# A change to a kernel

A Trainium2 kernel in Tile. Each change is traced through the code before it is run; then its result is given, and at the end why.

## The inputs

From the reference program:

~~~python
D_MODEL = 1024
BATCH = 1
SEQ = 256
DEPTH = 2
N_MIXERS = 2
N_A_LAYERS = (DEPTH + 1) // 2
N_B_LAYERS = DEPTH // 2
HGRN_EXPAND = 128
HGRN_HEADS = D_MODEL // HGRN_EXPAND
HGRN_FDIM = HGRN_HEADS * HGRN_EXPAND
HGRN_IDIM = D_MODEL // HGRN_HEADS
HGRN_CHUNK = 64
ATTN_HEADS = 8
ATTN_HEAD_DIM = D_MODEL // ATTN_HEADS
MOBA_BLOCK = 256
MOBA_TOPK = 3
MOBA_QCHUNK = 32
REL_BUCKETS = 32
REL_MAX_DISTANCE = 1024
D_FF = -(-(8 * D_MODEL) // (3 * 256)) * 256
RMS_EPS = 1e-6
kernel_name = "hgrn2_moba_interleaved_hybrid"
_drawn_inputs = setup_inputs
def setup_inputs(seed: int = 0) -> dict:
    key = jax.random.key(seed)
    ks = jax.random.split(key, 14)
    nrm = lambda k, shape, fan_in: jax.random.normal(k, shape, jnp.float32) * (fan_in ** -0.5)
    gain = lambda k, shape: 1.0 + 0.02 * jax.random.normal(k, shape, jnp.float32)
    return {
        "x": jax.random.normal(ks[0], (BATCH, SEQ, D_MODEL), jnp.float32),
        "norm_mix": gain(ks[1], (DEPTH, D_MODEL)),
        "norm_ffn": gain(ks[2], (DEPTH, D_MODEL)),
        "hgrn_w_in": nrm(ks[3], (N_A_LAYERS, D_MODEL, 2 * HGRN_FDIM + 2 * D_MODEL), D_MODEL),
        "hgrn_lb_logits": 1.0 + 0.1 * jax.random.normal(ks[4], (N_A_LAYERS + 1, HGRN_FDIM), jnp.float32),
        "hgrn_out_norm": gain(ks[5], (N_A_LAYERS, D_MODEL)),
        "hgrn_w_out": nrm(ks[6], (N_A_LAYERS, D_MODEL, D_MODEL), D_MODEL),
        "moba_w_in": nrm(ks[7], (N_B_LAYERS, D_MODEL, 3 * D_MODEL), D_MODEL),
        "moba_w_out": nrm(ks[8], (N_B_LAYERS, D_MODEL, D_MODEL), D_MODEL),
        "rel_bias_table": 0.5 * jax.random.normal(ks[9], (REL_BUCKETS, ATTN_HEADS), jnp.float32),
        "ffn_w13": nrm(ks[10], (DEPTH, D_MODEL, 2 * D_FF), D_MODEL),
        "ffn_w2": nrm(ks[11], (DEPTH, D_FF, D_MODEL), D_FF),
        "final_norm": gain(ks[12], (D_MODEL,)),
    }
def setup_inputs(seed=0):
    import zlib
    import numpy as np
    out = dict(_drawn_inputs(seed))
    spreads = {}
    factors = {'norm_mix': 3.82,
     'norm_ffn': 2.915,
     'hgrn_lb_logits': 6.041,
     'hgrn_out_norm': 4.554,
     'final_norm': 2.883}
    for name, (base, spread) in spreads.items():
        noise = np.random.default_rng([zlib.crc32(name.encode()), seed]).standard_normal(out[name].shape)
        drawn = base * np.exp(spread * noise) if base else spread * noise
        out[name] = __import__('jax').numpy.asarray(drawn.astype(out[name].dtype))
    for name, factor in factors.items():
        out[name] = (out[name] * factor).astype(out[name].dtype)
    return out
~~~

## The kernel

This version passes the check below. Parts that the changes do not touch are left out, as marked.

~~~python
from contextlib import ExitStack
import concourse.bass as bass
import concourse.tile as tile
from concourse import mybir
from concourse._compat import with_exitstack
from concourse.masks import make_identity
FT = mybir.dt.float32
FR = mybir.dt.float32r
I32 = mybir.dt.int32
U8 = mybir.dt.uint8
AF = mybir.ActivationFunctionType
OP = mybir.AluOpType
P = 128
S = 256
D = 1024
DFF = 2816
NH = 8
KT = D // P
FTN = DFF // P
EPS = 1e-6
SCALE = float(P) ** -0.5
MASKED = -1.0e30
MAGIC = 0x5F3759DF
CHUNK = 1024
SUB = 1024
FIRST = (512, 512, 512, 512)
LEVELS = (1, 2, 4, 8, 16)
BUCKET_STARTS = tuple(range(17)) + (21, 27, 35, 46, 59, 77, 99, 128, 166, 216)
def weight_plan():
    plan = []
    def token_major(name, c0):
        for k in range(KT - 2):
            for nh in range(2):
                plan.append((name, 0, k, c0 + 512 * nh, 512))
        for nh in range(2):
            for k in (KT - 2, KT - 1):
                plan.append((name, 0, k, c0 + 512 * nh, 512))
    def column(name, layer, c0, ks=range(KT)):
        for k in ks:
            plan.append((name, layer, k, c0, P))
    def rows(name, layer, k):
        for j in range(KT):
            plan.append((name, layer, k, P * j, P))
    def last_rows(name, layer, nk):
        for j in range(KT):
            column(name, layer, P * j, (nk - 2, nk - 1))
    def all_rows(name):
        for k in range(KT - 2):
            rows(name, 0, k)
        last_rows(name, 0, KT)
    def ffn(layer):
        for k in range(KT - 2):
            for j in range(4):
                plan.append(("ffn_w13", layer, k, P * j, P))
                plan.append(("ffn_w13", layer, k, DFF + P * j, P))
        for j in range(4):
            for half in range(2):
                column("ffn_w13", layer, half * DFF + P * j, (KT - 2, KT - 1))
        def w2(k):
            if layer == 0:
                rows("ffn_w2", layer, k)
            else:
                for nh in range(2):
                    plan.append(("ffn_w2", layer, k, 512 * nh, 512))
        for j in range(4, FTN):
            column("ffn_w13", layer, P * j)
            column("ffn_w13", layer, DFF + P * j)
            w2(j - 4)
        for k in range(FTN - 4, FTN - 2):
            w2(k)
        if layer == 0:
            last_rows("ffn_w2", layer, FTN)
        else:
            w2(FTN - 2)
            w2(FTN - 1)
    token_major("hgrn_w_in", 2 * D)
    for h in range(NH):
        column("hgrn_w_in", 0, D + P * h)
        column("hgrn_w_in", 0, P * h)
        column("hgrn_w_in", 0, 3 * D + P * h)
    all_rows("hgrn_w_out")
    ffn(0)
    token_major("moba_w_in", 2 * D)
    for h in range(NH):
        column("moba_w_in", 0, P * h)
        column("moba_w_in", 0, D + P * h)
    all_rows("moba_w_out")
    ffn(1)
    return plan
NCOLS = sum(p[4] for p in weight_plan())
NCHUNK = NCOLS // CHUNK
assert NCHUNK * CHUNK == NCOLS
class Buf:
    def __init__(self, ring):
        self.ring, self.tile, self.readers, self.writers, self.held = ring, None, [], [], False
    def __getitem__(self, i):
        return self.tile[i]
class Ring:
    def __init__(self, make, bufs):
        self.make, self.bufs, self.past = make, bufs, []
    def new(self, held=False):
        b = Buf(self)
        b.held = held
        return b
class Op:
    __slots__ = ("eng", "cost", "fn", "deps", "alloc", "due", "seq", "end", "nbytes", "early")
class Order:
    LAT = 130.0
    WINDOW = 450.0
    EARLY = 1500.0
    def __init__(self):
        self.clock = {"V": 0.0, "A": 0.0, "G": 0.0, "S": 0.0}
        self.now = 0.0
        self.tile = 0.0
        self.dma = 0.0
        self.wait = {"V": [], "A": [], "G": [], "S": [], "T": []}
        self.seq = 0
    def op(self, eng, cost, fn, reads=(), writes=(), alloc=(), due=0.0, nbytes=0, early=None):
        o = Op()
        o.early = self.EARLY if early is None else early
        o.eng, o.cost, o.fn, o.alloc, o.nbytes = eng, cost, fn, tuple(alloc), nbytes
        o.due, o.end, o.seq = self.tile + due, None, self.seq
        self.seq += 1
        deps = []
        for b in reads:
            deps += b.writers
        for b in writes:
            deps += b.readers
        o.deps = [d for d in dict.fromkeys(deps)]
        for b in reads:
            b.readers.append(o)
        for b in tuple(writes) + o.alloc:
            b.writers.append(o)
        self.wait[eng].append(o)
        return o
    def free_at(self, ring):
        if len(ring.past) < ring.bufs:
            return 0.0
        b = ring.past[-ring.bufs]
        if b.held:
            return None
        t = 0.0
        for u in b.readers + b.writers:
            if u.end is None:
                return None
            t = max(t, u.end)
        return t
    def ready(self, o):
        t = 0.0
        for d in o.deps:
            if d.end is None:
                return None
            t = max(t, d.end)
        for b in o.alloc:
            f = self.free_at(b.ring)
            if f is None:
                return None
            t = max(t, f)
        return t + self.LAT
# ... lines 160 to 175 left out
    def pick(self, eng, limit):
        best = None
        for o in self.wait[eng]:
            if best is not None and (o.due, o.seq) > (best[0].due, best[0].seq):
                continue
            t = self.ready(o)
            if t is not None and t <= limit - (o.early if eng == "T" else 0.0):
                best = (o, t)
        return best
# ... lines 185 to 200 left out
        for _ in range(20000):
# ... lines 202 to 212 left out
        raise RuntimeError([(o.eng, o.due, o.fn) for w in self.wait.values() for o in w][:20])
    def written(self, *bufs):
        def cond():
            t = 0.0
            for b in bufs:
                if not b.writers:
                    return None
                for w in b.writers:
                    if w.end is None:
                        return None
                    t = max(t, w.end)
            return t + self.LAT
        self.need(cond)
    def main(self, cost, tiles=0.0):
        self.now += cost
        self.tile += tiles
    def flush(self):
        while any(self.wait.values()):
            self.pump()
            self.now += 25.0
def cv(n, fast=False):
    return ((n / 2 if fast else n) + 66) / 0.96
def ca(n, ptr=0):
    return n / 1.2 + 93 + 93 * ptr
def cg(n):
    return 150 + 2.1 * n
def ct(n):
    return 4 * max(n, P) / 2.4 + 3
MM = 109.2
@with_exitstack
def hybrid_trunk(ctx: ExitStack, tc: tile.TileContext, wts, xT, par, gfin, tab, onehot, masks, out):
    nc = tc.nc
    V, A, G, T = nc.vector, nc.scalar, nc.gpsimd, nc.tensor
    ctx.enter_context(tc.manual_schedule())
    sb = ctx.enter_context(tc.tile_pool(name="sb", bufs=1))
    ps = ctx.enter_context(tc.tile_pool(name="ps", bufs=4, space=bass.MemoryType.PSUM))
    dr = ctx.enter_context(tc.tile_pool(name="dr", bufs=1, space=bass.MemoryType.DRAM))
    od = Order()
    rings = {}
    def ring(tag, shape, bufs, dt=FT):
        if tag not in rings:
            rings[tag] = Ring(lambda: sb.tile(shape, dt, name=tag, tag=tag, bufs=bufs), bufs)
        return rings[tag]
    def new(tag, shape, bufs=1, dt=FT, held=False):
        return ring(tag, shape, bufs, dt).new(held)
    def alias(tag, other, shape, dt=FT):
        o = rings[other]
        wide = [P, S + 48] if other in ("q1", "k1") else shape
        rings[tag] = Ring(lambda: sb.tile(wide, dt, name=tag, tag=other, bufs=o.bufs)[:, :shape[1]], o.bufs)
        rings[tag].past = o.past
    def lay_out():
        sb.tile([P, 96], FT, name="lead")
        for t in ("whi", "wlo"):
            ring(t, [P, SUB], NSUB, FR).make()
        sb.tile([P, 48], FT, name="gap")
# ... lines 268 to 270 left out
        for part in "qk":
            sb.tile([P, 16], FT, name=f"gap{part}1")
            rings[f"{part}1"] = Ring(lambda part=part: sb.tile([P, S + 48], FT, name=f"{part}1", tag=f"{part}1",
                                                              bufs=2)[:, :S], 2)
            rings[f"{part}1"].make()
            sb.tile([P, 16], FT, name=f"gap{part}2")
# ... lines 277 to 279 left out
    def fixed(tag, shape, dt=FT):
        b = new(tag, shape, 1, dt)
        b.tile = b.ring.make()
        return b
    for g in "AB":
        rings["ps" + g] = Ring(lambda g=g: ps.tile([P, 512], FT, name="ps" + g, tag=g, bufs=4), 4)
    def bank(g, held=False):
        return rings["ps" + g].new(held)
    def main_bank(g):
        b = bank(g, held=True)
        r = b.ring
        od.need(lambda: od.free_at(r))
        b.tile = r.make()
        r.past.append(b)
        return b
    class Mark:
        def __init__(self, end):
            self.end = end
    def wrote(b):
        b.writers = [Mark(od.now)]
    plan = weight_plan()
    RAW, NSUB = 6, 6
# ... lines 302 to 308 left out
    ws = {"piece": 0, "sub": 0, "col": 0, "made": 0}
# ... lines 310 to 326 left out
                od.op("V", cv(n, True), lambda h=h, r=r, n=n: V.tensor_copy(h[:, :n], r[:, :n]), reads=[r], alloc=[h],
                      due=due - 10)
# ... lines 329 to 331 left out
            od.op("V", cv(n), lambda h=h, lo=lo, r=r, o=o, n=n: V.tensor_tensor(
                lo[:, :n], r[:, o:o + n], h[:, :n].bitcast(FT), op=OP.subtract), reads=[r, h], alloc=[lo], due=due + .01)
            ws["made"] += 1
    class Piece:
        def __init__(self, i, c, n):
            self.i, self.c, self.n = i, c, n
        @property
        def hi(self):
            od.written(hi_b[self.i])
            return hi_b[self.i][:, self.c:self.c + self.n]
        @property
        def lo(self):
            od.written(lo_b[self.i])
            return lo_b[self.i][:, self.c:self.c + self.n]
    keep = {"from": None}
    def piece(name, layer, k, c0, n):
        assert plan[ws["piece"]] == (name, layer, k, c0, n), (plan[ws["piece"]], (name, layer, k, c0, n))
        ws["piece"] += 1
        if ws["col"] == subs[ws["sub"]][2]:
            ws["sub"] += 1
            ws["col"] = 0
            if keep["from"] is None:
                free_subs(ws["sub"])
        i, c = ws["sub"], ws["col"]
        make_subs(i + NSUB + 4)
        ws["col"] += n
        return Piece(i, c, n)
    def free_subs(upto):
        for j in range(max(0, upto - 12), upto):
            if hi_b[j].held:
                hi_b[j].held = lo_b[j].held = False
                hi_b[j].readers.append(Mark(od.now))
                lo_b[j].readers.append(Mark(od.now))
    def mm(o, a, b, start=False, stop=False):
        T.matmul(o, a, b, start=start, stop=stop, skip_group_check=True)
    class X:
        def __init__(self, tag, k, bufs=2):
            self.h = new(f"{tag}h{k}", [P, S], bufs, FR, held=True)
            self.l = new(f"{tag}l{k}", [P, S], bufs, FR, held=True)
        @property
        def hi(self):
            od.written(self.h)
            return self.h.tile
        @property
        def lo(self):
            od.written(self.l)
            return self.l.tile
        def free(self):
            for b in (self.h, self.l):
                b.held = False
                b.readers.append(Mark(od.now))
    def mm_w(o, w, x, start=False, stop=False):
        mm(o, w.hi, x.hi, start=start)
        od.main(MM)
        mm(o, w.lo, x.hi)
        od.main(MM)
        mm(o, w.hi, x.lo, stop=stop)
        od.main(MM, 1)
        od.pump()
    def mm_x(o, x, w, tt, start=False, stop=False, cost=2 * MM, tiles=2.0):
        c = slice(tt * P, tt * P + P)
        mm(o, x.hi[:, c], w.hi, start=start)
        od.main(cost, tiles / 3)
        mm(o, x.hi[:, c], w.lo)
        od.main(cost, tiles / 3)
        od.pump()
        mm(o, x.lo[:, c], w.hi, stop=stop)
        od.main(cost, tiles / 3)
        od.pump()
    warm = sb.tile([P, 1], FT, name="warm")
    V.memset(warm, 0.0)
    A.activation(warm, warm, AF.Copy)
    ones = sb.tile([P, 1], FT, name="ones")
    V.memset(ones, 1.0)
    mhalf = sb.tile([P, 2], FT, name="mhalf")
    V.memset(mhalf, -0.5)
    ident = sb.tile([P, P], FT, name="ident")
    make_identity(nc, ident)
    wb = main_bank("A")
    for _ in range(8):
        mm(wb[:, :P], ident, ident, start=True, stop=True)
    wb.held = False
    od.clock["A"] = 2900.0
    od.now = 1000.0
    pv = fixed("pv", [P, 8, KT])
    od.op("S", 60, lambda: A.dma_start(pv.tile, par), writes=[pv], nbytes=32768, due=-100)
    hT = sb.tile([P, KT, S], FT, name="hT")
# ... lines 419 to 423 left out
    NMK = 2 * P + 64 * 2 * len(LEVELS)
# ... lines 425 to 427 left out
    od.op("S", 60, lambda: nc.sync.dma_start(mk.tile, masks), writes=[mk], nbytes=NMK * P, due=65)
# ... lines 429 to 431 left out
    od.op("S", 60, lambda: nc.sync.dma_start(oh.tile, onehot), writes=[oh], nbytes=60000, due=100)
    od.op("S", 60, lambda: nc.sync.dma_start(tb[:32, :], tab), writes=[tb], nbytes=4000, due=100)
    gain = lambda i: pv[:, i, :]
    def split_x(x, k, g, due):
        hi, lo, h = x[k].h, x[k].l, hb[k]
        od.op("A", ca(S, 1), lambda: A.activation(hi.tile, hT[:, k, :], AF.Copy, scale=gain(g)[:, k:k + 1]),
              reads=[h, pv], alloc=[hi], due=due)
        od.op("V", 396, lambda: V.scalar_tensor_tensor(lo.tile, hT[:, k, :], gain(g)[:, k:k + 1], hi.tile.bitcast(FT),
                                                       op0=OP.mult, op1=OP.subtract),
              reads=[h, pv, hi], alloc=[lo], due=due + .1)
    class Stats:
        def __init__(self):
            self.acc = None
        def add(self, fn, n, bs, due):
            if self.acc is None:
                self.acc = a = new("sqacc", [P, 512], 2)
                od.op("A", ca(n), lambda: A.activation(a[:, :n], fn(), AF.Square), reads=bs, alloc=[a], due=due)
            else:
                a = self.acc
                s = new("sq", [P, 512], 2)
                od.op("A", ca(n), lambda: A.activation(s[:, :n], fn(), AF.Square), reads=bs, alloc=[s], due=due)
                od.op("V", cv(n), lambda: V.tensor_tensor(a[:, :n], a[:, :n], s[:, :n], op=OP.add),
                      reads=[s, a], writes=[a], due=due)
        def add_half(self, i, fn, bs, due):
            c = slice(i % 2 * S, i % 2 * S + S)
            if i % 2 == 0:
                self.part = new(*(("sqacc", [P, 512], 2) if self.acc is None else ("sq", [P, 512], 2)))
            s = self.part
            od.op("A", ca(S), lambda: A.activation(s[:, c], fn(), AF.Square), reads=bs if i % 2 == 0 else [*bs, s],
                  due=due, **(dict(alloc=[s]) if i % 2 == 0 else dict(writes=[s])))
            if i % 2 and self.acc is None:
                self.acc = s
            elif i % 2:
                a = self.acc
                od.op("V", cv(512), lambda: V.tensor_tensor(a.tile, a.tile, s.tile, op=OP.add), reads=[s, a], writes=[a],
                      due=due)
        def finish(self, g, due):
            a = self.acc
            b = bank(g)
            od.op("V", cv(S), lambda: V.tensor_tensor(a[:, :S], a[:, :S], a[:, S:], op=OP.add), reads=[a], writes=[a],
                  due=due)
            def sums():
                for tt in range(2):
                    mm(b[:, tt:tt + 1], a[:, tt * P:tt * P + P], ones, start=(tt == 0), stop=True)
            od.op("T", 430, sums, reads=[a], alloc=[b], due=due, early=700.0)
            v = new("nv", [P, 2], 2)
            od.op("V", 80, lambda: V.tensor_scalar(v.tile, b[:, :2], 1.0 / D, EPS, op0=OP.mult, op1=OP.add),
                  reads=[b], alloc=[v], due=due - 40)
            self.col = y = new("ny", [P, 2], 4)
            od.op("G", 500, lambda: G.tensor_tensor(y.tile, v.tile, mhalf, op=OP.pow), reads=[v], alloc=[y], due=due)
            c = bank(g)
            def spread():
                for tt in range(2):
                    T.transpose(c[:, tt * P:tt * P + P], y[:, tt:tt + 1].to_broadcast([P, P]), ident)
            od.op("T", 220, spread, reads=[y], alloc=[c], due=due, early=700.0)
            self.row = r = new("rrow", [P, S], 2)
            od.op("A", ca(S), lambda: A.activation(r.tile, c[:, :S], AF.Copy), reads=[c], alloc=[r], due=due - 40)
    def residual(i, b, x, g, stats, row, due):
        h2 = hT[:, 2 * i:2 * i + 2, :]
        flat = lambda: b[:, :].rearrange("p (j t) -> p j t", j=2)
        if row is not None:
            t = new("yt", [P, 2, S], 2)
            od.op("V", cv(512), lambda: V.tensor_tensor(t.tile, flat(), row.tile.unsqueeze(1).to_broadcast([P, 2, S]),
                                                        op=OP.mult), reads=[b, row], alloc=[t], due=due)
            od.op("V", cv(512), lambda: V.tensor_tensor(h2, t.tile, h2, op=OP.add), reads=[t], writes=hb[2 * i:2 * i + 2], due=due)
        else:
            od.op("V", cv(512), lambda: V.tensor_tensor(h2, flat(), h2, op=OP.add), reads=[b], writes=hb[2 * i:2 * i + 2], due=due)
        for k in (2 * i, 2 * i + 1):
            split_x(x, k, g, due)
        stats.add(lambda: h2.rearrange("p j t -> p (j t)"), 512, hb[2 * i:2 * i + 2], due + 8)
    def out_rows(name, layer, k, us, banks, nk, done):
        if k == nk - 2:
            return
        ks = (k - 1, k) if k == nk - 1 else (k,)
        for j in range(KT):
            b, s = banks[j // 2], (j % 2) * S
            for kk in ks:
                mm_w(b[:, s:s + S], piece(name, layer, kk, P * j, P), us[kk], start=(kk == 0 and j % 2 == 0),
                     stop=(kk == nk - 1))
            if k == nk - 1 and j % 2:
                wrote(b)
                done(j // 2)
                b.held = False
        for kk in ks:
            us[kk].free()
    def token_major(name, c0, x, g, evac):
        banks = [[main_bank(g) for _ in range(2)] for _ in range(2)]
        for k in range(KT - 2):
            for nh in range(2):
                w = piece(name, 0, k, c0 + 512 * nh, 512)
                for tt in range(2):
                    mm_x(banks[nh][tt][:, :], x[k], w, tt, start=(k == 0))
        for nh in range(2):
            keep["from"] = ws["sub"]
            w = [piece(name, 0, k, c0 + 512 * nh, 512) for k in (KT - 2, KT - 1)]
            for tt in range(2):
                b = banks[nh][tt]
                for n, k in enumerate((KT - 2, KT - 1)):
                    mm_x(b[:, :], x[k], w[n], tt, stop=(n == 1))
                wrote(b)
                evac(nh, tt, b)
                b.held = False
            keep["from"] = None
            free_subs(ws["sub"])
    def feature_major(name, layer, c0, x, g):
        b = main_bank(g)
        for k in range(KT):
            mm_w(b[:, :S], piece(name, layer, k, c0, P), x[k], start=(k == 0), stop=(k == KT - 1))
        wrote(b)
        b.held = False
        return b
    st0 = Stats()
    x0 = {k: X("x", k) for k in range(KT)}
    for k in range(KT):
        split_x(x0, k, 0, 8 * k - 5)
    for i in range(4):
        st0.add(lambda i=i: hT[:, 2 * i:2 * i + 2, :].rearrange("p j t -> p (j t)"), 512, hb[2 * i:2 * i + 2], 16 + 8 * i)
    st0.finish("A", 15)
    lbm, le, lb, oml = (fixed(n, [P, KT]) if n != "le" else fixed(n, [P, 2, KT]) for n in ("lbm", "le", "lb", "oml"))
    od.op("V", 80, lambda: V.tensor_tensor(lbm.tile, gain(5), gain(6), op=OP.max), reads=[pv], writes=[lbm], due=12)
    for i in range(2):
        od.op("V", 80, lambda i=i: V.tensor_tensor(le[:, i], gain(5 + i), lbm.tile, op=OP.subtract), reads=[lbm],
              writes=[le], due=12)
    od.op("A", 110, lambda: A.activation(le.tile, le.tile, AF.Exp), reads=[le], writes=[le], due=12)
    od.op("V", 80, lambda: V.tensor_tensor(lbm.tile, le[:, 0], le[:, 1], op=OP.add), reads=[le], writes=[lbm], due=30)
    od.op("V", 120, lambda: V.reciprocal(lbm.tile, lbm.tile), reads=[lbm], writes=[lbm], due=30)
    od.op("V", 80, lambda: V.tensor_tensor(lb.tile, le[:, 0], lbm.tile, op=OP.mult), reads=[le, lbm], writes=[lb], due=30)
    od.op("V", 80, lambda: V.tensor_scalar(oml.tile, lb.tile, -1.0, 1.0, op0=OP.mult, op1=OP.add), reads=[lb],
          writes=[oml], due=30)
    xs = {k: X("x", k) for k in range(KT)}
    def scaled_x(k):
        f = new("xsf", [P, S], 3)
        hi, lo = xs[k].h, xs[k].l
        due = 72 + 1.5 * k
        od.op("V", 396, lambda: V.scalar_tensor_tensor(f.tile, hT[:, k, :], gain(0)[:, k:k + 1], st0.row.tile,
                                                       op0=OP.mult, op1=OP.mult), reads=[st0.row, hb[k]],
              alloc=[f], due=due)
        od.op("A", ca(S), lambda: A.activation(hi.tile, f.tile, AF.Copy), reads=[f], alloc=[hi], due=due)
        od.op("V", cv(S), lambda: V.tensor_tensor(lo.tile, f.tile, hi.tile.bitcast(FT), op=OP.subtract),
              reads=[f, hi], alloc=[lo], due=due)
    for k in range(KT):
        scaled_x(k)
    ii = new("ii", [P, 2, D])
    ii.tile = ii.ring.make()
    ii.ring.past.append(ii)
    def evac_i(nh, tt, b):
        od.op("A", ca(512, 1), lambda: A.activation(ii[:, tt, 512 * nh:512 * nh + 512], b[:, :], AF.Copy,
                                                    scale=st0.col[:, tt:tt + 1]),
              reads=[b, st0.col], writes=[ii], due=4)
    token_major("hgrn_w_in", 2 * D, x0, "B", evac_i)
    pms = [fixed(f"pm{i}", [P, 3, P]) for i in range(2)]
    for t in pms:
        od.op("G", 300, lambda t=t: G.memset(t.tile, 0.0), writes=[t], due=0)
    us = {}
    sto = Stats()
    def normed(h, b, due):
        if h:
            return b, lambda: b[:, :S]
        t = new("xsf", [P, S], 3)
        od.op("V", cv(S), lambda: V.tensor_tensor(t.tile, b[:, :S], st0.row.tile, op=OP.mult), reads=[b, st0.row],
              alloc=[t], due=due)
        return t, lambda: t.tile
    class Core:
        def __init__(self, h):
            self.h = h
            self.f = new("ff", [P, S], 2)
            self.so = new("so", [P, S], 3)
            self.Q = {m: new(f"q{m}", [P, S], 2) for m in (1, 2, 4, 8, 16, 32, 64)}
            self.K = {m: new(f"k{m}", [P, S], 2) for m in (1, 2, 4, 8, 16, 32, 64)}
            self.tot = {1: self.f}
        def forget(self, b):
            h, f = self.h, self.f
            b, src = normed(h, b, 6)
            sg = new("sgf", [P, S], 2)
            od.op("A", ca(S), lambda: A.activation(sg.tile, src(), AF.Sigmoid), reads=[b], alloc=[sg], due=6)
            od.op("A", ca(S, 2), lambda: A.activation(f.tile, sg.tile, AF.Identity, scale=oml[:, h:h + 1],
                                                      bias=lb[:, h:h + 1]), reads=[sg, oml, lb], alloc=[f], due=6)
            k1 = self.K[1]
            od.op("A", ca(S), lambda: A.activation(k1.tile, f.tile, AF.Identity, scale=-1.0, bias=1.0), reads=[f],
                  alloc=[k1], due=7)
            for m in (1, 2, 4, 8, 16, 32):
                a, t = self.tot[m], new(f"tot{2 * m}", [P, S // (2 * m)], 2)
                self.tot[2 * m] = t
                def prod(a=a, t=t):
                    v = a.tile.rearrange("p (b z) -> p b z", z=2)
                    G.tensor_tensor(t.tile, v[:, :, 0], v[:, :, 1], op=OP.mult)
                od.op("G", cg(S // (2 * m)), prod, reads=[a], alloc=[t], due=8)
        def query(self, b):
            f, q1 = self.f, self.Q[1]
            b, src = normed(self.h, b, 6)
            sg = new("sgq", [P, S], 3)
            self.mov = mov = new("mov", [P, 2, 192], 2)
            two = lambda t: t.rearrange("p (a t) -> p a t", a=2)
            od.op("A", ca(S), lambda: A.activation(sg.tile, src(), AF.Sigmoid), reads=[b], alloc=[sg], due=6)
            od.op("V", cv(S), lambda: V.tensor_tensor(mov[:, :, :P], two(src()), two(sg.tile), op=OP.mult),
                  reads=[b, sg], alloc=[mov], due=6)
            od.op("V", cv(S), lambda: V.tensor_tensor(two(q1.tile), mov[:, :, :P], two(f.tile), op=OP.mult),
                  reads=[mov, f], alloc=[q1], due=7)
            od.op("A", ca(P), lambda: A.activation(
                mov[:, :, P:], q1.tile.rearrange("p (a t z) -> p a t z", a=2, z=2)[:, :, :, 1], AF.Copy),
                reads=[q1], writes=[mov], due=8)
            for n, m in enumerate((1, 2, 4, 8, 16, 32, 64)):
                self.step(m, 9 + 3 * n)
            self.scores(30)
        def gate(self, b):
            so = self.so
            b, src = normed(self.h, b, 12)
            od.op("A", ca(S), lambda: A.activation(so.tile, src(), AF.Sigmoid), reads=[b], alloc=[so], due=12)
        def step(self, m, due):
            Q, K, tot = self.Q, self.K, self.tot[m]
            nb = S // (2 * m)
            if m < 64:
                q, qn, k, kn = Q[m], Q[2 * m], K[m], K[2 * m]
                v4 = lambda t: t.tile.rearrange("p (b z m) -> p b z m", z=2, m=m)
                bc = lambda z: tot.tile.rearrange("p (b z) -> p b z", z=2)[:, :, z:z + 1].to_broadcast([P, nb, m])
                od.op("V", cv(P), lambda: V.tensor_tensor(v4(qn)[:, :, 1], v4(q)[:, :, 1], bc(0), op=OP.mult),
                      reads=[q, tot], alloc=[qn], due=due)
                od.op("V", cv(P), lambda: V.tensor_tensor(v4(kn)[:, :, 0], v4(k)[:, :, 0], bc(1), op=OP.mult),
                      reads=[k, tot], alloc=[kn], due=due)
                o = od.op("A", ca(P), lambda: A.activation(v4(qn)[:, :, 0], v4(q)[:, :, 0], AF.Copy), reads=[q],
                          writes=[qn], due=due + .1)
                o.deps.append(qn.writers[0])
                o = od.op("A", ca(P), lambda: A.activation(v4(kn)[:, :, 1], v4(k)[:, :, 1], AF.Copy), reads=[k],
                          writes=[kn], due=due + .1)
                o.deps.append(kn.writers[0])
                if m == 32:
                    v2 = lambda t: t.tile.rearrange("p (a x) -> p a x", a=2)
                    od.op("A", ca(64), lambda: A.activation(v2(k)[:, :, 96:128], v2(kn)[:, :, 0:32], AF.Copy), reads=[kn],
                          writes=[k], due=due + .2)
                    od.op("A", ca(P), lambda: A.activation(
                        q.tile.rearrange("p (a y z x) -> p a y z x", a=2, y=2, z=2)[:, :, :, 0],
                        v2(qn)[:, :, 64:128].rearrange("p a (y x) -> p a y x", y=2), AF.Copy), reads=[qn], writes=[q],
                        due=due + .2)
                return
            self.q128, self.k128 = q, k = new("q128", [P, P], 2), new("k128", [P, P], 2)
            Q, K = Q[64], K[64]
            def last():
                A.activation(q[:, 64:], Q[:, 192:], AF.Copy, scale=tot[:, 2:3])
                A.activation(q[:, :64], Q[:, P:192], AF.Copy)
                A.activation(k[:, :64], K[:, :64], AF.Copy, scale=tot[:, 1:2])
                A.activation(k[:, 64:], K[:, 64:P], AF.Copy)
            od.op("A", 4 * ca(64) + 186, last, reads=[Q, K, tot], alloc=[q, k], due=due)
        def scores(self, due):
            h, Q, K, mov = self.h, self.Q, self.K, self.mov
            pm = pms[h % 2]
            moff = {m: 2 * P + P * i for i, m in enumerate(LEVELS)}
            def take(b, c, m, stride=64):
                dst = pm.tile.rearrange("p a (b z m) -> p a b z m", z=2, m=m)
                src = b[:, c:c + 2 * stride].rearrange("p (a x) -> p a x", a=2)[:, :, stride - 64:]
                src = src.rearrange("p a (b m) -> p a b m", m=m)
                msk = mk[:, moff[m]:moff[m] + P].rearrange("p (a b m) -> p a b m", a=2, m=m)
                r = P - m
                V.copy_predicated(dst[:r, 0:3:2, :, 1], msk[:r], src[:r])
            def level(b, c, m):
                o = Q[m].tile.rearrange("p (a b z m) -> p a b z m", a=2, z=2, m=m)[:, :, :, 1]
                for a in range(2):
                    mm(b[:P - m, c + 64 * a:c + 64 * a + 64], K[m][:, a * P:a * P + P - m], o[:, a], start=True, stop=True)
            b0 = bank("A")
            def s0():
                for a in range(2):
                    mm(b0[:, 192 * a:192 * a + 192], K[1][:, a * P:a * P + P], mov[:, a], start=(a == 0), stop=True)
            od.op("T", 2 * ct(192), s0, reads=[K[1], mov], alloc=[b0], due=due)
            def s0e():
                v = b0[:, :384].rearrange("p (a x) -> p a x", a=2)
                V.copy_predicated(pm[:, 0:3:2, :], mk[:, :2 * P].rearrange("p (a x) -> p a x", a=2), v[:, :, :P])
            od.op("V", cv(S), s0e, reads=[b0, mk], writes=[pm], due=due)
            od.op("V", cv(P), lambda: take(b0, 0, 1, 192), reads=[b0, mk], writes=[pm], due=due)
            for m in (2, 8):
                b = bank("A")
                o1 = od.op("T", 2 * ct(64), lambda b=b, m=m: level(b, 0, m), reads=[K[m], Q[m]], alloc=[b], due=due)
                o2 = od.op("T", 2 * ct(64), lambda b=b, m=m: level(b, P, 2 * m), reads=[K[2 * m], Q[2 * m]], writes=[b],
                           due=due)
                o2.deps.append(o1)
                for i in range(2):
                    od.op("V", cv(P), lambda b=b, m=m, i=i: take(b, P * i, m << i), reads=[b, mk], writes=[pm], due=due)
            b3 = bank("A")
            def both():
                for a in range(2):
                    c = slice(a * P, a * P + P)
                    mm(b3[:, c], K[32][:, c], Q[32][:, c], start=True, stop=True)
            o2 = od.op("T", 2 * ct(P), both, reads=[K[32], Q[32]], alloc=[b3], due=due)
            o3 = od.op("T", ct(P), lambda: mm(b3[:, 2 * P:3 * P], self.k128.tile, self.q128.tile, start=True, stop=True),
                       reads=[self.k128, self.q128], writes=[b3], due=due)
            o3.deps.append(o2)
            def far():
                v = b3[:, :2 * P].rearrange("p (a x) -> p a x", a=2)
                w = b3[:, :2 * P].rearrange("p (a y z x) -> p a y z x", a=2, y=2, z=2)[:, :, :, 0]
                to = pm[:, 0:3:2, 64:128].rearrange("p a (y x) -> p a y x", y=2)
                A.activation(pm[0:32, 0:3:2, 32:64], v[0:32, :, 32:64], AF.Copy)
                A.activation(pm[64:96, 0:3:2, 96:128], v[64:96, :, 96:128], AF.Copy)
                A.activation(to[32:64], w[32:64], AF.Copy)
                A.activation(to[0:32], w[96:128], AF.Copy)
                A.activation(pm[:, 1, :], b3[:, 2 * P:3 * P], AF.Copy)
            od.op("A", 680, far, reads=[b3], writes=[pm], due=due)
            b4 = bank("A")
            hs = slice(h * P, h * P + P)
            def values():
                mm(b4[:, :S], ii[:, 0, hs], pm[:, 0:2, :].rearrange("p a t -> p (a t)"), start=True)
                mm(b4[:, P:S], ii[:, 1, hs], pm[:, 2, :], stop=True)
            od.op("T", ct(S) + ct(P), values, reads=[ii, pm], alloc=[b4], due=due)
            self.b4 = b4
        def result(self):
            h, so, b4 = self.h, self.so, self.b4
            due = 30
            us[h] = X("x", h)
            hi, lo = us[h].h, us[h].l
            u = new("u", [P, S], 3)
            od.op("V", 396, lambda: V.scalar_tensor_tensor(u.tile, b4[:, :S], gain(4)[:, h:h + 1], so.tile, op0=OP.mult,
                                                           op1=OP.mult), reads=[b4, so], alloc=[u], due=due)
            sto.add_half(h, lambda: b4[:, :S], [b4], due)
            od.op("A", ca(S), lambda: A.activation(hi.tile, u.tile, AF.Copy), reads=[u], alloc=[hi], due=due)
            od.op("V", cv(S), lambda: V.tensor_tensor(lo.tile, u.tile, hi.tile.bitcast(FT), op=OP.subtract),
                  reads=[u, hi], alloc=[lo], due=due)
    for h in range(NH):
        c = Core(h)
        xx = xs if h else x0
        c.forget(feature_major("hgrn_w_in", 0, D + P * h, xx, "B"))
        c.query(feature_major("hgrn_w_in", 0, P * h, xx, "B"))
        c.gate(feature_major("hgrn_w_in", 0, 3 * D + P * h, xx, "B"))
        c.result()
        if h == 0:
            for k in range(KT):
                x0[k].free()
    for k in range(KT):
        xs[k].free()
    sto.finish("A", 40)
    ring("yt", [P, 2, S], 2)
    for n, m in enumerate((1, 2, 4, 8, 16, 32, 64)):
        alias(f"hh{n}", f"q{m}", [P, S], FR)
        alias(f"hl{n}", f"k{m}", [P, S], FR)
    alias("lg", "mov", [P, 2, 192])
    alias("pt", "sq", [P, 512])
    x1 = {k: X("x", k) for k in range(KT)}
    st1 = Stats()
    banks = [main_bank("B") for _ in range(4)]
    for k in range(KT):
        out_rows("hgrn_w_out", 0, k, us, banks, KT, lambda i: residual(i, banks[i], x1, 2, st1, sto.row, 4 * i))
    st1.finish("B", 30)
    REP = 16
    scr = dr.tile([P, 384], FT, name="scr")
    scr_b = Buf(None)
    e = new("be", [P, 384])
    eb = bank("B")
    tbr = new("tbr", [33, P])
    od.op("A", ca(P), lambda: A.activation(tbr.tile.rearrange("b (h r) -> b h r", r=REP),
                                           tb.tile.unsqueeze(2).to_broadcast([33, NH, REP]), AF.Copy),
          reads=[tb], alloc=[tbr], due=80)
    od.op("T", ct(384), lambda: mm(eb[:, :384], tbr.tile, oh.tile, start=True, stop=True), reads=[tbr, oh], alloc=[eb], due=80)
    od.op("A", ca(384), lambda: A.activation(e.tile, eb[:, :384], AF.Copy), reads=[eb], alloc=[e], due=80)
    od.op("G", 1000, lambda: G.dma_start(scr, e.tile), reads=[e], writes=[scr_b], nbytes=196608, due=80)
    for a in range(P // REP):
        od.op("G", 1000, lambda a=a: G.dma_start(
            bt[REP * a:REP * a + REP, :].rearrange("p (h s) -> p h s", h=NH),
            bass.AP(tensor=scr.tensor, offset=scr.offset + 127 - REP * a, ap=[[383, REP], [REP * 384, NH], [1, S]])),
            reads=[scr_b], writes=[bt], nbytes=131072, due=90)
    def swiglu(layer, x, stats, gu, down):
        hs = {}
        def hidden(j, b):
            gs = new("sgq", [P, S], 3)
            sg = new("u", [P, S], 3)
            due = 6
            od.op("V", cv(S), lambda: V.tensor_tensor(gs.tile, b[:, :S], stats.row.tile, op=OP.mult),
                  reads=[b, stats.row], alloc=[gs], due=due)
            od.op("A", ca(S), lambda: A.activation(sg.tile, gs.tile, AF.Sigmoid), reads=[gs], alloc=[sg], due=due)
            od.op("V", cv(S), lambda: V.tensor_tensor(gs.tile, gs.tile, sg.tile, op=OP.mult), reads=[sg], writes=[gs], due=due)
            od.op("V", cv(S), lambda: V.tensor_tensor(sg.tile, b[:, S:], gs.tile, op=OP.mult), reads=[b, gs], writes=[sg],
                  due=due)
            x = X("h", j % 7)
            hi, lo = x.h, x.l
            od.op("A", ca(S), lambda: A.activation(hi.tile, sg.tile, AF.Copy), reads=[sg], alloc=[hi], due=due + 6)
            od.op("V", cv(S), lambda: V.tensor_tensor(lo.tile, sg.tile, hi.tile.bitcast(FT), op=OP.subtract),
                  reads=[sg, hi], alloc=[lo], due=due + 6)
# ... lines 804 to 848 left out
    acc = {}
    def down0(k, hs, last=False):
        if not acc:
            acc[0] = [main_bank("B") for _ in range(4)]
        for kk in range(k, FTN if last else k + 1):
            out_rows("ffn_w2", 0, kk, hs, acc[0], FTN, lambda i: residual(i, acc[0][i], x2, 1, st2, st1.row, 4 * i))
# ... lines 855 to 869 left out
                o = od.op("V", cv(P) + 60, lambda w=w, c=c: V.scalar_tensor_tensor(
                    w[:, P:], b[:, c], st2.col[:, 0:1], w[:, :P].bitcast(FT), op0=OP.mult, op1=OP.subtract),
                    reads=[b, st2.col, w], writes=[w], due=4)
# ... lines 873 to 877 left out
    def attend(h, qb, kb):
# ... lines 879 to 881 left out
        od.op("V", 396, lambda: V.scalar_tensor_tensor(q.tile, qb[:, :S], SCALE, st2.row.tile, op0=OP.mult, op1=OP.mult),
              reads=[qb, st2.row], alloc=[q], due=2)
        od.op("V", cv(S), lambda: V.tensor_tensor(k.tile, kb[:, :S], st2.row.tile, op=OP.mult), reads=[kb, st2.row],
              alloc=[k], due=4)
        od.op("A", ca(S), lambda: A.activation(kh.tile, k.tile, AF.Copy), reads=[k], alloc=[kh], due=5)
        od.op("A", ca(P), lambda: A.activation(qs[:, :P], q[:, P:], AF.Copy), reads=[q], alloc=[qs], due=5)
        od.op("V", cv(P), lambda: V.tensor_tensor(qs[:, P:], q[:, P:], qs[:, :P].bitcast(FT), op=OP.subtract),
              reads=[q, qs], writes=[qs], due=5)
        od.op("V", cv(S), lambda: V.tensor_tensor(kl.tile, k.tile, kh.tile.bitcast(FT), op=OP.subtract),
              reads=[k, kh], alloc=[kl], due=5)
# ... lines 892 to 896 left out
        b = bank("B")
        def scores():
            mm(b[:, :P], q[:, :P], k[:, :P], start=True, stop=True)
            mm(b[:, P:384], qs[:, :P], kh.tile)
            mm(b[:, P:384], qs[:, P:], kh.tile)
            mm(b[:, P:384], qs[:, :P], kl.tile, stop=True)
        od.op("T", ct(P) + 3 * MM, scores, reads=[q, k, qs, kh, kl], alloc=[b], due=8)
        def logits():
            for tt, c, hc in parts:
                V.tensor_tensor_reduce(lg(c), b[:, c], bt[:, hc], 1.0, -3.0e38, OP.add, OP.max, mx[:, tt:tt + 1])
            V.tensor_scalar(mx.tile, mx.tile, -1.0, None, op0=OP.mult)
        od.op("V", cv(P) + cv(S) + 200, logits, reads=[b, bt], alloc=[lgb, mx], due=10)
        def exps():
            for tt, c, _ in parts:
                A.activation(lg(c), lg(c), AF.Exp, bias=mx[:, tt:tt + 1], accum_out=sm[:, tt:tt + 1])
        od.op("A", 1000, exps, reads=[lgb, mx], writes=[lgb], alloc=[sm], due=12)
        def norm():
            V.reciprocal(sm.tile, sm.tile)
            for tt, c, _ in parts:
                V.tensor_scalar(lg(c), lg(c), sm[:, tt:tt + 1], None, op0=OP.mult)
        od.op("V", 500, norm, reads=[lgb, sm], writes=[lgb], due=14)
        b2 = bank("B")
        def flip():
            for i in range(3):
                T.transpose(b2[:, i * P:i * P + P], lg(slice(i * P, i * P + P)), ident)
        od.op("T", 330, flip, reads=[lgb], alloc=[b2], due=16)
        od.op("A", ca(S), lambda: A.activation(ph.tile, b2[:, :S], AF.Copy), reads=[b2], alloc=[ph], due=18)
        od.op("A", ca(P), lambda: A.activation(pt(slice(0, P)), b2[:, S:384], AF.Copy), reads=[b2], alloc=[ptb], due=18)
        od.op("V", cv(S), lambda: V.tensor_tensor(pl.tile, b2[:, :S], ph.tile.bitcast(FT), op=OP.subtract),
              reads=[b2, ph], alloc=[pl], due=18)
        b3 = bank("B")
        def values():
            w = vsplit[h]
            mm(b3[:, :S], w[:, :P], ph.tile, start=True)
            mm(b3[:, :S], w[:, P:], ph.tile)
            mm(b3[:, :S], w[:, :P], pl.tile)
            mm(b3[:, P:S], vv[:, 1, hs], pt(slice(0, P)), stop=True)
# ... lines 934 to 936 left out
        od.op("A", ca(S), lambda: A.activation(hi.tile, b3[:, :S], AF.Copy), reads=[b3], alloc=[hi], due=22)
        od.op("V", cv(S), lambda: V.tensor_tensor(lo.tile, b3[:, :S], hi.tile.bitcast(FT), op=OP.subtract),
              reads=[b3, hi], alloc=[lo], due=22)
# ... lines 940 to 953 left out
    od.op("S", 60, lambda: A.dma_start(gf.tile, gfin.to_broadcast([P, D])), writes=[bt], nbytes=524288, due=60)
    od.op("A", ca(D), lambda: A.activation(gf.tile, gf.tile, AF.Copy, scale=-(float(D) ** 0.5) / 2), reads=[bt],
          writes=[gf], due=100)
    ht = new("ii", [P, 2, D])
    def flip_h(tt, half):
        b = bank("B")
        def turn():
            for i in range(4):
                T.transpose(b[:, i * P:i * P + P], hT[:, 4 * half + i, tt * P:tt * P + P], ident)
        od.op("T", 450, turn, reads=hb, alloc=[b], due=100)
        al = dict(alloc=[ht]) if (tt, half) == (0, 0) else dict(writes=[ht])
        o = od.op("A", ca(512), lambda: A.activation(ht[:, tt, 512 * half:512 * half + 512], b[:, :], AF.Copy),
                  reads=[b], due=100 + tt + half, **al)
        if o.alloc == ():
            o.deps.append(ht.writers[0])
# ... lines 969 to 971 left out
    FIN = ((0, 0, 512), (1, 0, 512))
    class Final:
        def __init__(self, tt):
            self.tt = tt
            self.y = new("raw", [P, SUB], RAW)
            self.g = new("raw", [P, SUB], RAW)
            self.s = new("fs", [P, 3], 2)
# ... lines 979 to 984 left out
            def add():
                V.scalar_tensor_tensor(y[:, c], b[:, o:o + n], st3.col[:, tt:tt + 1], ht[:, tt, c], op0=OP.mult, op1=OP.add)
# ... lines 987 to 994 left out
        def end(self):
# ... lines 996 to 999 left out
            def total():
                V.tensor_scalar(w[:, :1], s[:, :1], s[:, 1:2], D * EPS, op0=OP.add, op1=OP.add)
            od.op("V", 80, total, reads=[s], alloc=[w], due=due)
            od.op("A", 100, lambda: A.activation(a.tile, w[:, :1], AF.Sqrt), reads=[w], alloc=[a], due=due)
            od.op("V", 110, lambda: V.reciprocal(z.tile, a.tile), reads=[a], alloc=[z], due=due)
            def better():
                V.scalar_tensor_tensor(a.tile, z.tile, w[:, :1], z.tile, op0=OP.mult, op1=OP.mult)
                V.scalar_tensor_tensor(z.tile, a.tile, -3.0, z.tile, op0=OP.add, op1=OP.mult)
            od.op("V", 330, better, reads=[w, z, a], writes=[z, a], due=due)
            for i, (nh, o, n) in enumerate(FIN):
                c = slice(512 * nh + o, 512 * nh + o + n)
                if i == 0:
                    od.op("A", ca(n, 1), lambda c=c: A.activation(y[:, c], self.g[:, c], AF.Copy, scale=z.tile),
                          reads=[z, self.g], writes=[y], due=due)
# ... lines 1014 to 1017 left out
                od.op("S", 60, lambda c2=c2, e=(A, nc.sync)[i]: e.dma_start(out[tt * P:tt * P + P, c2], y[:, c2]),
                      reads=[y], nbytes=262144, due=due)
    def down1(k, hs, last=False):
        if not acc1:
            acc1[0] = [[main_bank("A") for _ in range(2)] for _ in range(2)]
# ... lines 1023 to 1047 left out
def _constants():
# ... lines 1049 to 1057 left out
    m = [np.tile(np.eye(P, dtype=np.float32), (1, 2))]
    for lv in LEVELS:
        t = np.arange(P).reshape(-1, 2, lv)[:, 1].reshape(1, -1)
        ok = ((s // (2 * lv)) == (t // (2 * lv))) & ((s // lv) % 2 == 0)
        m.append(np.tile(ok.astype(np.float32), (1, 2)))
    return onehot, np.concatenate(m, axis=1).astype(np.uint8)
def kernel(**inputs):
# ... lines 1065 to 1080 left out
    aps = [nc.dram_tensor(n, v.shape, mybir.dt.from_np(v.dtype), kind="ExternalInput").ap() for n, v in arrays.items()]
    aps.append(nc.dram_tensor("out_0_dram", (S, D), FT, kind="ExternalOutput").ap())
# ... lines 1083 to 1087 left out
~~~

## The check

Each version is built for the chip and then run in the instruction-level simulator with its race detector on. The run must end, and the outputs must be finite and agree with the reference within bounds. A version can fail by a data race, a semaphore race, a deadlock, NaN or inf, wrong values, a read of memory that it has not written, or a refusal by the build. The simulator fills memory that was never written with NaN and refuses most reads of bytes that still belong to an earlier tile. Tile gives a tile its slot at its first write; tiles of one tag take their slots in the order in which the code first writes them, while other ready work may be reordered; a deadlock over slots is found when the kernel is built. The race detector takes semaphore waits and drains, with what follows from them, as order. Queue order serves between TensorE's matmuls and transposes, except in the row-tile case below; on another engine it does not order a compute instruction's write after an earlier compute instruction's read, whatever the distance. It also counts as data races, when nothing orders them, two engines on one PSUM bank and 32-partition quadrant, reads included; two matmuls from different row tiles of one tiling mode into one bank and quadrant; and two Pool instructions in which different Q7 cores both read or both write the same 16 partitions, the cores being counted from each operand's start partition. A wait on an engine's compute instruction covers its earlier compute instructions. Most reads of SBUF or PSUM bytes last written under another tensor's name are refused, padding included.

## Change 1, to the kernel above

~~~diff
--- before.py
+++ after.py
@@ -26,6 +26,23 @@
 FIRST = (512, 512, 512, 512)
 LEVELS = (1, 2, 4, 8, 16)
 BUCKET_STARTS = tuple(range(17)) + (21, 27, 35, 46, 59, 77, 99, 128, 166, 216)
+EARLY_HEADS = 2
+def opening():
+    wide = [(2 * D + 512 * n, 512) for n in range(2)]
+    narrow = [(o + P * h, P) for h in range(EARLY_HEADS) for o in (D, 0, 3 * D)]
+    plan, at = [], 0
+    for k in range(KT - 2):
+        todo = [list(wide), list(narrow)]
+        while todo[0] or todo[1]:
+            room = CHUNK - at
+            some = todo[1] if todo[1] and (not todo[0] or room < 512 or (room < CHUNK and room % 512)) else todo[0]
+            c, n = some.pop(0)
+            plan.append(("hgrn_w_in", 0, k, c, n))
+            at = (at + n) % CHUNK
+    for c, n in narrow + wide:
+        for k in (KT - 2, KT - 1):
+            plan.append(("hgrn_w_in", 0, k, c, n))
+    return plan
 def weight_plan():
     plan = []
     def token_major(name, c0):
@@ -73,8 +90,8 @@
         else:
             w2(FTN - 2)
             w2(FTN - 1)
-    token_major("hgrn_w_in", 2 * D)
-    for h in range(NH):
+    plan.extend(opening())
+    for h in range(EARLY_HEADS, NH):
         column("hgrn_w_in", 0, D + P * h)
         column("hgrn_w_in", 0, P * h)
         column("hgrn_w_in", 0, 3 * D + P * h)
@@ -479,13 +496,12 @@
                   reads=[b], alloc=[v], due=due - 40)
             self.col = y = new("ny", [P, 2], 4)
             od.op("G", 500, lambda: G.tensor_tensor(y.tile, v.tile, mhalf, op=OP.pow), reads=[v], alloc=[y], due=due)
-            c = bank(g)
             def spread():
                 for tt in range(2):
-                    T.transpose(c[:, tt * P:tt * P + P], y[:, tt:tt + 1].to_broadcast([P, P]), ident)
-            od.op("T", 220, spread, reads=[y], alloc=[c], due=due, early=700.0)
+                    T.transpose(b[:, S + tt * P:S + tt * P + P], y[:, tt:tt + 1].to_broadcast([P, P]), ident)
+            od.op("T", 220, spread, reads=[y], writes=[b], due=due, early=700.0)
             self.row = r = new("rrow", [P, S], 2)
-            od.op("A", ca(S), lambda: A.activation(r.tile, c[:, :S], AF.Copy), reads=[c], alloc=[r], due=due - 40)
+            od.op("A", ca(S), lambda: A.activation(r.tile, b[:, S:], AF.Copy), reads=[b], alloc=[r], due=due - 40)
     def residual(i, b, x, g, stats, row, due):
         h2 = hT[:, 2 * i:2 * i + 2, :]
         flat = lambda: b[:, :].rearrange("p (j t) -> p j t", j=2)
@@ -562,7 +578,7 @@
     def scaled_x(k):
         f = new("xsf", [P, S], 3)
         hi, lo = xs[k].h, xs[k].l
-        due = 72 + 1.5 * k
+        due = 84 + 1.5 * k - od.tile
         od.op("V", 396, lambda: V.scalar_tensor_tensor(f.tile, hT[:, k, :], gain(0)[:, k:k + 1], st0.row.tile,
                                                        op0=OP.mult, op1=OP.mult), reads=[st0.row, hb[k]],
               alloc=[f], due=due)
@@ -578,17 +594,63 @@
         od.op("A", ca(512, 1), lambda: A.activation(ii[:, tt, 512 * nh:512 * nh + 512], b[:, :], AF.Copy,
                                                     scale=st0.col[:, tt:tt + 1]),
               reads=[b, st0.col], writes=[ii], due=4)
-    token_major("hgrn_w_in", 2 * D, x0, "B", evac_i)
+    wides = {2 * D + 512 * n: [main_bank("B") for _ in range(2)] for n in range(2)}
+    cols = [o + P * h for h in range(EARLY_HEADS) for o in (D, 0, 3 * D)]
+    halves = [main_bank("A") for _ in range(len(cols) // 2)]
+    spots = {c: (halves[i // 2], i % 2 * S) for i, c in enumerate(cols)}
+    for _, _, k, c, n in opening()[:-2 * (len(cols) + 2)]:
+        w = piece("hgrn_w_in", 0, k, c, n)
+        if n == 512:
+            for tt in range(2):
+                mm_x(wides[c][tt][:, :], x0[k], w, tt, start=(k == 0))
+        else:
+            b, o = spots[c]
+            mm_w(b[:, o:o + S], w, x0[k], start=(k == 0 and o == 0))
+    cores = {}
+    def finished(i):
+        h, what = i // 3, i % 3
+        b, o = spots[cols[i]]
+        if what == 0:
+            cores[h] = Core(h)
+        v = View(b, o)
+        (cores[h].forget, cores[h].query, cores[h].gate)[what](v)
+    def close():
+        for i, c in enumerate(cols):
+            b, o = spots[c]
+            for k in (KT - 2, KT - 1):
+                mm_w(b[:, o:o + S], piece("hgrn_w_in", 0, k, c, P), x0[k], stop=(k == KT - 1))
+            if o:
+                wrote(b)
+                finished(i - 1)
+                finished(i)
+                b.held = False
+        for nh in range(2):
+            c = 2 * D + 512 * nh
+            keep["from"] = ws["sub"]
+            w = [piece("hgrn_w_in", 0, k, c, 512) for k in (KT - 2, KT - 1)]
+            for tt in range(2):
+                b = wides[c][tt]
+                for n, k in enumerate((KT - 2, KT - 1)):
+                    mm_x(b[:, :], x0[k], w[n], tt, stop=(n == 1))
+                wrote(b)
+                evac_i(nh, tt, b)
+                b.held = False
+            keep["from"] = None
+            free_subs(ws["sub"])
     pms = [fixed(f"pm{i}", [P, 3, P]) for i in range(2)]
     for t in pms:
         od.op("G", 300, lambda t=t: G.memset(t.tile, 0.0), writes=[t], due=0)
     us = {}
     sto = Stats()
+    class View:
+        def __init__(self, b, o):
+            self.b, self.o = b, o
     def normed(h, b, due):
-        if h:
+        if h >= EARLY_HEADS:
             return b, lambda: b[:, :S]
+        b, o = b.b, b.o
         t = new("xsf", [P, S], 3)
-        od.op("V", cv(S), lambda: V.tensor_tensor(t.tile, b[:, :S], st0.row.tile, op=OP.mult), reads=[b, st0.row],
+        od.op("V", cv(S), lambda: V.tensor_tensor(t.tile, b[:, o:o + S], st0.row.tile, op=OP.mult), reads=[b, st0.row],
               alloc=[t], due=due)
         return t, lambda: t.tile
     class Core:
@@ -632,7 +694,8 @@
                 reads=[q1], writes=[mov], due=8)
             for n, m in enumerate((1, 2, 4, 8, 16, 32, 64)):
                 self.step(m, 9 + 3 * n)
-            self.scores(30)
+            if self.h >= EARLY_HEADS:
+                self.scores(30)
         def gate(self, b):
             so = self.so
             b, src = normed(self.h, b, 12)
@@ -742,16 +805,18 @@
             od.op("A", ca(S), lambda: A.activation(hi.tile, u.tile, AF.Copy), reads=[u], alloc=[hi], due=due)
             od.op("V", cv(S), lambda: V.tensor_tensor(lo.tile, u.tile, hi.tile.bitcast(FT), op=OP.subtract),
                   reads=[u, hi], alloc=[lo], due=due)
-    for h in range(NH):
+    close()
+    for k in range(KT):
+        x0[k].free()
+    for h in range(EARLY_HEADS):
+        cores[h].scores(12 + 4 * h)
+        cores[h].result()
+    for h in range(EARLY_HEADS, NH):
         c = Core(h)
-        xx = xs if h else x0
-        c.forget(feature_major("hgrn_w_in", 0, D + P * h, xx, "B"))
-        c.query(feature_major("hgrn_w_in", 0, P * h, xx, "B"))
-        c.gate(feature_major("hgrn_w_in", 0, 3 * D + P * h, xx, "B"))
+        c.forget(feature_major("hgrn_w_in", 0, D + P * h, xs, "B"))
+        c.query(feature_major("hgrn_w_in", 0, P * h, xs, "B"))
+        c.gate(feature_major("hgrn_w_in", 0, 3 * D + P * h, xs, "B"))
         c.result()
-        if h == 0:
-            for k in range(KT):
-                x0[k].free()
     for k in range(KT):
         xs[k].free()
     sto.finish("A", 40)
~~~

### Trace

1. The hunks, in order.
- `opening()` and `EARLY_HEADS = 2`: a new order for the first weight pieces, with columns of heads 0 and 1 mixed into the token-major part.
- `weight_plan`: uses `opening()`, then columns for heads 2 to 7.
- `Stats.finish`: the second bank `c` goes; `spread` writes columns 256..511 of `b`, and `r` reads them.
- `scaled_x`: only `due` changes.
- Main loop: four B banks `wides`, three A banks `halves`, `finished`, `close`.
- `View` and `normed`: a column offset for heads below 2.
- `query`: `scores` is deferred for heads 0 and 1.
- Driver: `close()`, freeing of `x0`, then scores and results of heads 0 and 1, then heads 2..7 on `xs`.

2. Does any piece cross a sub boundary? Each k gives 2×512 + 6×128 = 1792 columns.
- k=0: at 0, wide to 512, wide to 1024 (0), six narrow to 768.
- k=1: room 256, so two narrow to 0, two wide to 0, four narrow to 512.
- k=2: room 512, and `room % 512` is 0, so wide to 0, wide to 512, six narrow to 256 (128 divides 1024).
- k=3: room 768 has remainder 256, so narrow, narrow to 512, wide to 0, wide to 512, four narrow to 0.
- k=4 repeats k=0 and k=5 repeats k=1, ending at 512.
- Tail: 12 narrow = 1536, from 512 to 2048, so 0; then four wide fill two subs exactly.

The table built from `FIRST` is left out. If the first four subs are 512 wide, columns 0..2047 hold wide, wide, four narrow, and 2+2 narrow, which also fits each one. The total is 6·1792 + 1536 + 2048 = 14336; before it was 8192 + 2·3072 = 14336. `NCHUNK` is unchanged and later pieces keep their alignment.

3. Does the consumption order meet the assert in `piece`? `opening()[:-2 * (len(cols) + 2)]` drops 16 entries; the tail has (6+2)·2 = 16. `close` walks `cols` with k 6, 7, then the two wides with k 6, 7, the order of `narrow + wide`. `cols` and `narrow` use the same (h, o) nesting. The asserts hold.

4. Is a sub freed while a piece of it is still to be used? In the loop each `w` is consumed before the next `piece` call. In the wide part of `close`, `keep["from"]` is set before the two calls, and both pieces lie in one sub; `free_subs(ws["sub"])` runs after the four `mm_x` groups. Marks are appended after the matmuls are issued, so the weights outlive their reads.

5. Accumulation in `halves`. Three banks hold two 256-column groups each. `start=(k == 0 and o == 0)`: the even column comes first because `narrow` is popped in order, so `first_mm` clears the bank's bits once. The odd column's first matmul has no start, finds clear bits in columns 256..511 and overwrites; the later ones add. The Trainium skill's PSUM page gives this as the working idiom for two groups on disjoint columns. `wides` start once per bank at k=0.

6. Can an engine read a half bank while TensorE still writes the other half? `finished(i - 1)` and `finished(i)` run only under `if o`, after both columns had k=7, and `wrote(b)` precedes them. i=1 gives forget(0), query(0); i=3 gate(0), forget(1); i=5 query(1), gate(1). `self.tot` and `self.Q` from forget and from construction exist before query. No overlap of read and write remains.

7. PSUM slots of tag A (4). `wb` came first and is unheld with no recorded users. `halves` take three, leaving one for st0's `b`: `free_at` looks four back. If sums come after the three, that is `wb`; if before, the third main bank looks back at `wb`. Both are free. With the old two-bank finish, the second bank would have met a held half; now `spread` reuses `b`. Afterwards score banks look back to `halves`, whose readers are the V multiplies of `normed`, needing `st0.row`, which needs no further bank. No cycle there.

8. Tag B (4). `wides` take all four and stay held until their evacuation is queued. `evac_i` needs only `st0.col`. The next `main_bank("B")`, for head 2, waits for `wides[2*D][0]`, whose `evac_i` can proceed. Later `finish("B")` calls ask for one bank where they asked for two; `b` lives until `r`, and `spread` depends on `y` and on the reader `v` of `b`. The demand drops.

9. `spread` into `b`. Columns 256..511 are written by two 128-column transposes; `r` reads `b[:, S:]`, all 256 of them. Does VectorE's read of `b[:, :2]` collide with the transposes? `writes=[b]` brings the reader `v` into the deps, and y is computed from v, so the transpose follows that read by data: V → G → T. ScalarE's read of `r` has both writers in its deps. Bits: sums set only columns 0 and 1 after clearing the bank, so columns 256 and up are overwritten whether or not a transpose carries a start.

10. `scores` deferred: who reads what first? `values` reads `ii`; `scores` is now created after `close()`, when all four `evac_i` are listed as writers, so it depends on all. Had scores stayed in `query`, `ii` would have lacked them. `pms` are made and memset before `close()` is called.

11. Slots whose readers are registered late: q, k, q128, k128, mov have 2 slots, and `so` has 3. Until the scores of heads 0 and 1 exist, only those two heads allocate. Head 2's allocations look back two to head 0, whose score ops are listed by then. `so` of head 3 looks back to head 0, whose `result` is listed. Nothing is overwritten early.

12. `x` rings (2 slots): x0, xs, then us. `x0[k].free()` precedes `result()`, so `us[0]` looks back to an unheld x0. xs may be emitted while x0 is held, since only one earlier entry exists. No wait on a held buffer remains.

13. `xsf` (3 slots) now serves eight scaled copies and six `normed` tiles. Each has readers on A or V that allocate xs, sgf, sgq, mov or so; none of those waits on another `xsf` tile. `due = 84 + 1.5 * k - od.tile` fixes an absolute priority and no dependence.

14. Names and closures. In `normed`, `b, o = b.b, b.o` rebinds before the lambda is made, so `b[:, o:o + S]` reads the Buf. `View` and `Core` are defined before `close()` is called. Values: head 1 now uses `x0` (gain without the row factor) and `normed` multiplies by `st0.row` for both early heads; heads 2..7 use `xs`. The arithmetic is equal up to rounding. `sto.add_half` keeps the order 0, 1, 2.

15. The bodies of `pump`, `need`, `make_subs` and the sub table are partly left out; the verdict rests on the printed dependency rules. No fault was found. The riskiest new access is the row broadcast sharing the bank with the sums, closed by `writes=[b]` together with `reads=[y]`; next is the three held A banks, closed by finish needing one bank only. The forecast is that the version passes.

Verdict before the run: it passes the check (chance of passing: 88 in 100).

### Result

The version passed the check.

## Why change 1 passed

A near version read memory that it had not written, or went out of bounds:

~~~text
RuntimeError: Attempt to read data for sbuf tensor ii_135 (id: 20) accessed memory that's uninitialized
~~~

From that version to this one:

~~~diff
--- before.py
+++ after.py
@@ -695,5 +695,6 @@
             for n, m in enumerate((1, 2, 4, 8, 16, 32, 64)):
                 self.step(m, 9 + 3 * n)
-            self.scores(30)
+            if self.h >= EARLY_HEADS:
+                self.scores(30)
         def gate(self, b):
             so = self.so
@@ -809,4 +810,5 @@
         x0[k].free()
     for h in range(EARLY_HEADS):
+        cores[h].scores(12 + 4 * h)
         cores[h].result()
     for h in range(EARLY_HEADS, NH):
~~~

`Order.op` takes an op's dependences once, at creation: `for b in reads: deps += b.writers`. A writer listed later is never waited for. `close()` calls `finished` for the six narrow columns before its wide loop calls `evac_i`, so `query` of heads 0 and 1 runs while `ii` has no writers. In the near version `query` also called `self.scores(30)`. Its `values` op, with `reads=[ii, pm]`, then carried no dependence on the four `evac_i` copies and could be emitted ahead of them. The message names that tensor: `ii_135`, "accessed memory that's uninitialized".

Here `if self.h >= EARLY_HEADS:` holds `scores` back, and `cores[h].scores(12 + 4 * h)` runs after `close()`, when all four `evac_i` stand among the writers of `ii`. `cores[h].result()` follows, so `self.b4` exists. In the kernel before the change the whole of `token_major(...)` with `evac_i` ran before any `Core` was made, which protected the same read.

The rule is in the printed code and the message agrees with it. The other new sharing, the row broadcast in the sums' bank, holds through `writes=[b]` and `reads=[y]`: the transposes wait for the read of `b[:, :2]`, and the copy to `r` waits for the transposes.

On a chip. No chip run of this version is shown, and a pass in the simulator leaves that open.

The trace in hindsight. The forecast was right. Step 10 decided it: `scores` "is now created after `close()`", and "Had scores stayed in `query`, `ii` would have lacked them", which is what the near version's run shows. The piece counts of steps 2 and 3 recount correctly: 1792 per k, a tail of 16 entries, 14336 columns.

One statement in step 7 rests on an order: "the second bank would have met a held half". That holds because the sums' bank is taken after the first half bank. Were it taken before all three, the list would be `wb`, `b` and three halves, and the fourth from the end would be `b` itself, not a half.

The pass settles the doubt about unseen `need`, `pump` and `make_subs`. Step 2's fit of the first four subs rested on a left-out table.

To carry over. When consumers are moved ahead of producers in a scheduler that records dependences at op creation, check for each buffer read that every writer's op is created before the reader's op, whatever the `due` values say.
